# A change to a kernel

A Trainium2 kernel in Tile for eight cores. Each change is traced through the code before it is run; then its result is given, and at the end why.

## The inputs

From the reference program:

~~~python
D_MODEL = 1024
BATCH = 1
SEQ = 256
DEPTH = 1
HEAD_DIM = 64
N_HEADS_A = 8
N_KV_A = 2
GROUP_A = N_HEADS_A // N_KV_A
N_HEADS_B = 8
WINDOW = 128
WIN_BLOCK = 128
T5_BUCKETS = 32
T5_MAX_DIST = 128
GRID_W = 64
NA_ROWS = 8
NA_COLS = 16
PEER_HEADS = 8
PEER_KEYS = 128
N_EXPERTS = PEER_KEYS * PEER_KEYS
PEER_QDIM = 256
PEER_HALF = PEER_QDIM // 2
PEER_TOPK = 16
PEER_CHUNK = 128
EPS = 1e-6
NEG = -1e30
W_QA = N_HEADS_A * HEAD_DIM
W_KVA = N_KV_A * HEAD_DIM
W_B = N_HEADS_B * HEAD_DIM
D_MIX = W_QA + W_B
D_IN = W_QA + 2 * W_KVA + 3 * W_B
IN_SPLITS = [W_QA, W_QA + W_KVA, W_QA + 2 * W_KVA, W_QA + 2 * W_KVA + W_B, W_QA + 2 * W_KVA + 2 * W_B]
kernel_name = "hymba_window_natten_peer_block"
_drawn_inputs = setup_float32
def setup_float32(seed: int = 0) -> dict:
    key = jax.random.key(0)
    ks = jax.random.split(key, 20)
    f32 = jnp.float32
    D = D_MODEL
    nrm = lambda k, shape, s: jax.random.normal(k, shape, f32) * s
    return {
        "x": nrm(ks[0], (BATCH, SEQ, D), 1.0),
        "c": nrm(ks[1], (BATCH, D), 1.0),
        "w_ada": nrm(ks[2], (DEPTH, D, 6 * D), 0.5 * D ** -0.5),
        "b_ada": nrm(ks[3], (DEPTH, 6 * D), 0.02),
        "norm1_g": 1.0 + nrm(ks[4], (DEPTH, D), 0.02),
        "w_in": nrm(ks[5], (DEPTH, D, D_IN), D ** -0.5),
        "sink_a": nrm(ks[6], (DEPTH, N_HEADS_A), 0.5),
        "t5_table": nrm(ks[7], (T5_BUCKETS, N_HEADS_A), 0.3),
        "rpb_b": nrm(ks[8], (DEPTH, N_HEADS_B, 2 * NA_ROWS - 1, 2 * NA_COLS - 1), 0.3),
        "out_norm_a": 1.0 + nrm(ks[9], (DEPTH, W_QA), 0.02),
        "out_norm_b": 1.0 + nrm(ks[10], (DEPTH, W_B), 0.02),
        "w_out": nrm(ks[11], (DEPTH, D_MIX, D), D_MIX ** -0.5),
        "norm2_g": 1.0 + nrm(ks[12], (DEPTH, D), 0.02),
        "w_query": nrm(ks[13], (DEPTH, D, PEER_HEADS * PEER_QDIM), D ** -0.5),
        "sub_keys": nrm(ks[14], (DEPTH, PEER_HEADS, 2, PEER_KEYS, PEER_HALF), PEER_HALF ** -0.5),
        "u_experts": nrm(ks[15], (DEPTH, N_EXPERTS, D), D ** -0.5),
        "v_experts": nrm(ks[16], (DEPTH, N_EXPERTS, D), 1.0),
        "final_g": 1.0 + nrm(ks[17], (D,), 0.02),
    }
def setup_float32(seed=0):
    import zlib
    import numpy as np
    out = dict(_drawn_inputs(seed))
    spreads = {}
    factors = {'norm1_g': 4.043,
     'sink_a': 8.0,
     'out_norm_a': 57.817,
     'out_norm_b': 56.133,
     'final_g': 25.518,
     'norm2_g': 15.888}
    for name, (base, spread) in spreads.items():
        noise = np.random.default_rng([zlib.crc32(name.encode()), seed]).standard_normal(out[name].shape)
        drawn = base * np.exp(spread * noise) if base else spread * noise
        out[name] = __import__('jax').numpy.asarray(drawn.astype(out[name].dtype))
    for name, factor in factors.items():
        out[name] = (out[name] * factor).astype(out[name].dtype)
    return out
def setup_inputs():
    return {k: jnp.asarray(v).astype(jnp.bfloat16) for k, v in setup_float32(0).items()}
~~~

## The kernel

This version passes the check below.

~~~python
import math
import numpy as np
import ml_dtypes
import concourse.bass as bass
from concourse import mybir
from concourse.masks import make_identity
F32 = mybir.dt.float32
F32R = mybir.dt.float32r
BF = mybir.dt.bfloat16
I32 = mybir.dt.int32
AF = mybir.ActivationFunctionType
OP = mybir.AluOpType
AX = mybir.AxisListType
EPS = 1e-6
NEG = -1e30
SHARD = ("core_a", "core_b", "hbm")
GROUPS = [list(range(8))]
def input_shard_spec():
    return {
        "c": (None, SHARD),
        "w_ada": (None, SHARD, None),
        "w_query": (None, None, SHARD),
        "sub_keys": (None, SHARD, None, None, None),
        "u_experts": (None, SHARD, None),
        "v_experts": (None, SHARD, None),
        "t5_table": (None, SHARD),
        "sink_a": (None, SHARD),
        "rpb_b": (None, SHARD, None, None),
    }
def t5_onehot():
    rel = np.arange(-255, 256)
    n = np.abs(rel)
    nf = np.maximum(n, 1).astype(np.float32)
    large = 8 + (np.log(nf / np.float32(8)) / np.float32(math.log(16.0)) * np.float32(8)).astype(np.int32)
    large = np.minimum(large, 15)
    bucket = np.where(rel > 0, 16, 0) + np.where(n < 8, n, large)
    oh = np.zeros((33, 511), np.float32)
    oh[bucket, np.arange(511)] = 8.0
    oh[:32, n > 128] = 0.0
    oh[32, n > 128] = 1.0
    return oh.astype(ml_dtypes.bfloat16)
def window_mask():
    cq = np.arange(64)
    st = np.clip(cq - 8, 0, 48)
    ck = np.arange(64)
    ok = (ck[None] >= st[:, None]) & (ck[None] < st[:, None] + 16)
    m = np.where(ok, 0.0, NEG)
    return np.tile(m, (2, 4)).astype(ml_dtypes.bfloat16)
def const_b():
    blk = np.kron(np.eye(2), np.ones((64, 64)))
    iota = np.tile(np.arange(128), (128, 1))
    sel = np.zeros((128, 2, 32))
    for r in range(8):
        for i in range(16):
            for c in range(2):
                sel[r * 16 + i, c, c * 16 + i] = 1.0
    same_t = np.kron(np.ones((8, 8)), np.eye(16))
    rs8 = np.zeros((128, 128))
    for base in (0, 64):
        rs8[base:base + 8] = np.kron(np.eye(8), np.ones((1, 16)))
    parts = [blk, iota, sel.reshape(128, 64), same_t, rs8]
    return np.concatenate(parts, 1).astype(ml_dtypes.bfloat16)
def kernel(tc, ins, outs):
    nc = tc.nc
    out = outs[0]
    ET = mybir.EngineType
    PE, ACT, DVE, POOL, SP = nc.tensor, nc.scalar, nc.vector, nc.gpsimd, nc.sync
    def dep(later, earlier):
        tc.add_manual_dep(later.ins, earlier.ins.name,
                          mybir.DependencyInfo(mybir.DependencyClass.Sync, mybir.DependencyReason.DATA), reason="pace")
    def bc(ap, axis, n):
        a = ap.unsqueeze(axis)
        shp = list(a.shape)
        shp[axis] = n
        return a.to_broadcast(shp)
    def exchange(dst, src, **kw):
        with tc.collective(replica_groups=GROUPS, shared_outs=[dst], sems=1) as cc:
            (recv,) = cc.sems
            inc = cc.remote_dma_broadcast_einops(dst, src, remote_sem=recv, **kw)
            cc.wait_inc(recv, inc, acquire=[dst])
    with tc.sbuf_pool(name="sb", bufs=1) as sb, tc.psum_pool(name="pm", bufs=1) as pm, \
            tc.tile_pool(name="dr", bufs=1, space=bass.MemoryType.DRAM) as dr, \
            tc.manual_schedule(engines={ET.PE, ET.Activation, ET.DVE, ET.SP}):
        early_cm = tc.sbuf_pool(name="early", bufs=1)
        early = early_cm.__enter__()
        late = None
        def t(name, shape, dt=F32):
            return sb.tile(shape, dt, name=name)
        def te(name, shape, dt=F32):
            return early.tile(shape, dt, name=name)
        def tl(name, shape, dt=F32):
            return late.tile(shape, dt, name=name)
        def ps(bank, shape, dt=F32):
            return pm.tile(shape, dt, name=f"bank{bank}", tag=f"bank{bank}", bufs=1)
        c_sb = t("c_sb", [128, 1], BF)
        ACT.dma_start(out=c_sb[:], in_=ins["c"][:, :].rearrange("a p -> p a"))
        t5c = t("t5c", [32, 1], BF)
        ACT.dma_start(out=t5c[:], in_=ins["t5_table"][:, :])
        ACT.preload_act_table_set("natural_log_exp_and_others")
        x_sb = te("x_sb", [128, 2, 1024], BF)
        for u in range(2):
            SP.dma_start(out=x_sb[:, u], in_=ins["x"][0, u * 128:(u + 1) * 128, :])
        wadaA = te("wadaA", [128, 2048], BF)
        SP.dma_start(out=wadaA[:], in_=ins["w_ada"][0, :, 0:2048])
        oh_d = nc.inline_tensor(t5_onehot(), name="t5oh")
        oh = te("oh", [33, 511], BF)
        ACT.dma_start(out=oh[:], in_=oh_d[:, :])
        wz = t("wz", [128, 640], BF)
        DVE.memset(wz[:], 0.0)
        E = te("E", [64, 7, 127], BF)
        DVE.memset(E[:], 0.0)
        rp = te("rp", [64, 7, 31], BF)
        ACT.dma_start(out=rp[:], in_=ins["rpb_b"][0, :, 4:11, :].to_broadcast([64, 7, 31]))
        wm_d = nc.inline_tensor(window_mask(), name="wm_c")
        wmask = te("wmask", [128, 256], BF)
        vecs = t("vecs", [80, 128], BF)
        POOL.dma_start(out=vecs[0:48, :], in_=ins["b_ada"][0].rearrange("(a b) -> a b", b=128))
        POOL.dma_start(out=vecs[48:56, :], in_=ins["norm1_g"][0].rearrange("(a b) -> a b", b=128))
        ident_t = t("ident", [128, 128], BF)
        make_identity(nc, ident_t[:])
        ident = ident_t[:]
        sinkb = t("sinkb", [128, 1], BF)
        POOL.dma_start(out=sinkb[:], in_=ins["sink_a"][0:1, 0:1].to_broadcast([128, 1]))
        POOL.dma_start(out=wmask[:], in_=wm_d[:, :])
        vecs2 = t("vecs2", [96, 128], BF)
        pid = SP.partition_id()
        kv = pid // 4
        win = te("win", [128, 6, 8, 64], BF)
        W = ins["w_in"][0]
        def load_win(g, base, off):
            return SP.dma_start(out=win[:, g], in_=W[:, base:base + 512 if base in (0, 768, 1280, 1792) else base + 128]
                                .rearrange("(k p) n -> p k n", p=128)[:, :, bass.ds(off, 64)])
        load_win(1, 512, kv * 64)
        warm_ps = ps(7, [128, 512])
        def warm(n):
            for _ in range(n):
                PE.matmul(warm_ps[:], wz[:, 0:128], wz[:, 128:640], start=True, stop=True, skip_group_check=True)
        warm(8)
        t5w = te("t5w", [33, 128], BF)
        DVE.memset(t5w[:], NEG)
        eps = t("eps", [128, 1])
        DVE.memset(eps[:], EPS)
        ones_t = t("ones", [128, 128], BF)
        DVE.memset(ones_t[:], 1.0)
        ones = ones_t[:]
        class Ada:
            def __init__(self, name, w, n, bank, pa=None):
                self.n, self.name = n, name
                self.pa = ps(bank, [128, n, 2])[:] if pa is None else pa
                for m in range(n):
                    PE.matmul(self.pa[:, m, :], w[:, m * 128:(m + 1) * 128], chl[:], start=True, stop=True, skip_group_check=True)
            def send(self):
                self.a1 = t(self.name + "1", [128, self.n])
                self.sent = DVE.tensor_reduce(out=self.a1[:], in_=self.pa, axis=AX.X, op=OP.add)
                self.a8 = t(self.name + "8", [128, 8, self.n])
                exchange(self.a8[:], self.a1[:], repeat="R p f -> S p R f")
                return self
            def reduce(self):
                red = t(self.name + "r", [128, self.n])
                DVE.tensor_reduce(out=red[:], in_=self.a8[:].rearrange("p r n -> p n r"), axis=AX.X, op=OP.add)
                return red
        ss = t("ss", [128, 2, 2])
        sm = t("sm", [128, 2])
        rstd = t("rstd", [128, 2])
        junk = te("junk", [128, 512], BF)
        junk3 = te("junk3", [128, 512], BF)
        xT = [ps(b, [128, 2, 256]) for b in range(4)]
        dhl = {}
        t5s = te("t5s", [128, 511], BF)
        d5 = dr.tile([128 * 511 + 512], BF, name="d5")
        dE = dr.tile([64 * 889 + 1024], BF, name="dE")
        def sqx(u):
            ACT.activation(junk[:], x_sb[:, u, 0:512], AF.Square, accum_out=ss[:, u, 0:1])
            DVE.scalar_tensor_tensor(out=junk3[:], in0=x_sb[:, u, 512:1024], scalar=1.0, in1=x_sb[:, u, 512:1024], op0=OP.mult, op1=OP.mult,
                                     accum_out=ss[:, u, 1:2])
        def sumx(u):
            DVE.tensor_add(sm[:, u:u + 1], ss[:, u, 0:1], ss[:, u, 1:2])
            ACT.activation(rstd[:, u:u + 1], sm[:, u:u + 1], AF.Ln, scale=1.0 / 1024, bias=eps[:])
            ACT.activation(rstd[:, u:u + 1], rstd[:, u:u + 1], AF.Exp, scale=-0.5)
        def diag(u):
            dh = te(f"dh{u}", [128, 128], BF)
            dl = te(f"dl{u}", [128, 128], BF)
            DVE.tensor_scalar(out=dh[:], in0=ident, scalar1=rstd[:, u:u + 1], scalar2=None, op0=OP.mult)
            DVE.scalar_tensor_tensor(out=dl[:], in0=ident, scalar=rstd[:, u:u + 1], in1=dh[:], op0=OP.mult, op1=OP.subtract)
            dhl[u] = dh, dl
        def transpose_x(u):
            dh, dl = dhl[u]
            for k in range(8):
                o = xT[k // 2][:, k % 2, u * 128:(u + 1) * 128]
                PE.matmul(o, x_sb[:, u, k * 128:(k + 1) * 128], dh[:], start=True, stop=False)
                PE.matmul(o, x_sb[:, u, k * 128:(k + 1) * 128], dl[:], start=False, stop=True)
        pt5 = ps(5, [128, 511])
        ce = t("ce", [128, 1])
        cf1 = t("cf1", [128, 1])
        chl = t("chl", [128, 2], BF)
        DVE.tensor_scalar(out=ce[:], in0=c_sb[:], scalar1=-1.0, scalar2=80.0, op0=OP.mult, op1=OP.min)
        DVE.tensor_copy(cf1[:], c_sb[:])
        sqx(0)
        ACT.activation(ce[:], ce[:], AF.Exp)
        sumx(0)
        DVE.tensor_scalar(out=ce[:], in0=ce[:], scalar1=1.0, scalar2=None, op0=OP.add)
        DVE.reciprocal(ce[:], ce[:])
        DVE.tensor_scalar(out=chl[:, 0:1], in0=cf1[:], scalar1=ce[:], scalar2=None, op0=OP.mult)
        DVE.scalar_tensor_tensor(out=chl[:, 1:2], in0=cf1[:], scalar=ce[:], in1=chl[:, 0:1], op0=OP.mult, op1=OP.subtract)
        DVE.tensor_copy(t5w[0:32, :], t5c[:].to_broadcast([32, 128]))
        sqx(1)
        diag(0)
        load_win(0, 0, pid * 64)
        load_win(2, 768, pid * 64)
        load_win(3, 1280, pid * 64)
        adaA = Ada("adaA", wadaA, 16, 4)
        PE.matmul(pt5[:], t5w[:], oh[:], start=True, stop=True)
        ACT.copy(t5s[:], pt5[:])
        sumx(1)
        adaA.send()
        DVE.tensor_scalar(out=E[:, :, 48:79], in0=rp[:], scalar1=8.0, scalar2=None, op0=OP.mult)
        SP.dma_start(out=dE[0:64 * 889].rearrange("(p f) -> p f", f=889), in_=E[:].rearrange("p a b -> p (a b)"))
        SP.dma_start(out=d5[0:128 * 511].rearrange("(p f) -> p f", f=511), in_=t5s[:])
        diag(1)
        transpose_x(0)
        transpose_x(1)
        pv = ps(6, [128, 56], BF)
        PE.transpose(pv[:], vecs[0:56, :], ident[0:56, 0:56])
        vT = t("vT", [128, 56])
        DVE.tensor_copy(vT[:], pv[:])
        warm(4)
        iot = []
        lab_n = t("lab_n", [128, 256], I32)
        iot.append(POOL.iota(lab_n[:], [[0, 2], [1, 128]], base=0, channel_multiplier=0))
        lab_c = t("lab_c", [128, 70], I32)
        iot.append(POOL.iota(lab_c[:, 0:32], [[16, 2], [1, 16]], base=0, channel_multiplier=0))
        iot.append(POOL.iota(lab_c[:, 32:62], [[16, 6], [1, 5]], base=32, channel_multiplier=0))
        iot.append(POOL.iota(lab_c[:, 62:70], [[16, 8]], base=128, channel_multiplier=0))
        load_win(4, 640, kv * 64)
        load_win(5, 1792, pid * 64)
        cb_d = nc.inline_tensor(const_b(), name="cb_c")
        cb = t("cb", [128, 576], BF)
        SP.dma_start(out=cb[:], in_=cb_d[:, :])
        xo = te("xo", [32, 1024], BF)
        for v in range(2):
            SP.dma_start(out=xo[16 * v:16 * v + 16, :], in_=ins["x"][0, bass.ds(pid * 16 + 128 * v, 16), :])
        SP.dma_start(out=vecs2[0:8, :], in_=ins["norm2_g"][0].rearrange("(a b) -> a b", b=128))
        SP.dma_start(out=vecs2[8:16, 0:64], in_=ins["out_norm_a"][0].rearrange("(a b) -> a b", b=64))
        SP.dma_start(out=vecs2[8:16, 64:128], in_=ins["out_norm_b"][0].rearrange("(a b) -> a b", b=64))
        SP.dma_start(out=vecs2[64:72, :], in_=ins["final_g"].rearrange("(a b) -> a b", b=128))
        bbx = te("bbx", [128, 2, 508], BF)
        bax = te("bax", [128, 2, 256], BF)
        d5v = d5[127:127 + 128 * 510].rearrange("(p f) -> p f", f=510)
        SP.dma_start(out=bax[:], in_=bass.AP(tensor=d5v.tensor, offset=d5v.offset, ap=[[510, 128], [128, 2], [1, 256]]))
        ba = [bax[:, 1 - u, :] for u in range(2)]
        for r2 in range(2):
            o = (1 - r2) * 127 + 63
            dEv = dE[o:o + 64 * 888].rearrange("(p f) -> p f", f=888)
            SP.dma_start(out=bbx[r2 * 64:r2 * 64 + 64],
                         in_=bass.AP(tensor=dEv.tensor, offset=dEv.offset, ap=[[888, 64], [254, 2], [1, 508]]))
        wadaB = te("wadaB", [128, 3072], BF)
        SP.dma_start(out=wadaB[:, 0:1536], in_=ins["w_ada"][0, :, 2048:3584])
        SP.dma_start(out=wadaB[:, 1536:3072], in_=ins["w_ada"][0, :, 3584:5120])
        blk, iota, sel = cb[:, 0:128], cb[:, 128:256], cb[:, 256:320]
        chain = []
        def paced(i, d=3):
            chain.append(i)
            if len(chain) > d:
                dep(chain[-1], chain[-1 - d])
            return i
        wout = te("wout", [128, 8, 1024], BF)
        wo_src = ins["w_out"][0].rearrange("(h r p) n -> h p r n", h=2, p=64)
        for c4 in range(4):
            for h in range(2):
                cs = slice(c4 * 256, (c4 + 1) * 256)
                paced(SP.dma_start(out=wout[h * 64:(h + 1) * 64, :, cs], in_=wo_src[h][:, :, cs]), 4)
        U = [sb.tile([128, 1024], BF, name=f"U{i}", tag="UV", bufs=20) for i in range(16)]
        V = [sb.tile([128, 1024], BF, name=f"V{i}", tag="UV", bufs=20) for i in range(16)]
        def load_u(i, d):
            return paced(SP.dma_start(out=U[i][:], in_=ins["u_experts"][0, i * 128:(i + 1) * 128, :]), d)
        for i in range(2):
            load_u(i, 4)
        wq = t("wq", [128, 8, 256], BF)
        wq_src = ins["w_query"][0].rearrange("(k p) n -> p k n", p=128)
        for h in range(2):
            paced(SP.dma_start(out=wq[:, 4 * h:4 * h + 4], in_=wq_src[:, 4 * h:4 * h + 4]), 4)
        sk = t("sk", [128, 2, 128], BF)
        paced(SP.dma_start(out=sk[:], in_=ins["sub_keys"][0, 0].rearrange("s n c -> n s c")), 4)
        load_u(2, 4)
        load_u(3, 3)
        wadaC = t("wadaC", [128, 1024], BF)
        held = [load_u(4, 3)]
        for i in range(5, 16):
            load_u(i, 3)
        paced(SP.dma_start(out=wadaC[:], in_=ins["w_ada"][0, :, 5120:6144]))
        for i in range(16):
            paced(SP.dma_start(out=V[i][:], in_=ins["v_experts"][0, i * 128:(i + 1) * 128, :]))
        winr = te("winr", [128, 8, 384], F32R)
        def cast(g, eng):
            dst = (0, 2, 1, 3, 4, 5)[g]
            return (eng.copy if eng is ACT else eng.tensor_copy)(winr[:, :, dst * 64:(dst + 1) * 64], win[:, g])
        cast(1, POOL)
        casts = [cast(0, POOL), cast(2, POOL)]
        sink8 = te("sink8", [128, 1], BF)
        DVE.tensor_scalar(out=sink8[:], in0=sinkb[:], scalar1=8.0, scalar2=None, op0=OP.mult)
        adaT = t("adaT", [128, 6, 8])
        adaf = adaT[:].rearrange("p g k -> p (g k)")
        sh1, sc1, ga1, sh2, sc2, ga2 = (adaT[:, g, :] for g in range(6))
        redA = adaA.reduce()
        DVE.tensor_add(adaf[:, 0:16], redA[:], vT[:, 0:16])
        G1 = t("G1", [128, 8])
        DVE.scalar_tensor_tensor(out=G1[:], in0=sc1, scalar=1.0, in1=vT[:, 48:56], op0=OP.add, op1=OP.mult)
        hT = te("hT", [128, 8, 256], F32R)
        korder = (0, 2, 1, 3, 4, 6, 5, 7)
        for k in range(8):
            src = xT[k // 2][:, k % 2, :]
            if (k // 2) % 2 == 0:
                ACT.activation(hT[:, k, :], src, AF.Identity, scale=G1[:, k:k + 1], bias=sh1[:, k:k + 1])
            else:
                DVE.tensor_scalar(out=hT[:, k, :], in0=src, scalar1=G1[:, k:k + 1], scalar2=sh1[:, k:k + 1], op0=OP.mult, op1=OP.add)
        casts += [cast(3, POOL), cast(4, POOL), cast(5, POOL)]
        for c_ in casts:
            dep(c_, adaA.sent)
        pq = ps(5, [128, 256])
        warm(2)
        pkk = ps(6, [128, 256])
        p4 = ps(4, [128, 512])
        pvv = p4[:, 0:256].rearrange("p (u d) -> p u d", u=2)
        for j, k in enumerate(korder):
            PE.matmul(pq[:], winr[:, k, 0:128], hT[:, k, :], start=(j == 0), stop=(j == 7))
            PE.matmul(pkk[:], winr[:, k, 128:256], hT[:, k, :], start=(j == 0), stop=(j == 7))
        qT = te("qT", [128, 256], F32R)
        kT = te("kT", [128, 256], F32R)
        bb = te("bb", [128, 2, 256], BF)
        ACT.copy(qT[:], pq[:])
        DVE.tensor_copy(kT[:], pkk[:])
        for u in range(2):
            DVE.tensor_tensor(out=bb[:, u, :].rearrange("p (r c) -> p r c", c=64), in0=bbx[:, 1 - u, :].rearrange("p (r c) -> p r c", c=127)[:, :, 0:64],
                              in1=wmask[:].rearrange("p (r c) -> p r c", c=64), op=OP.add)
        def vproj(u):
            for j, k in enumerate(korder):
                PE.matmul(pvv[:, u, :], hT[:, k, u * 128:(u + 1) * 128], winr[:, k, 256:384], start=(j == 0), stop=(j == 7))
        order = [(u, X) for X in (0, 1) for u in range(2)]
        sps = {}
        for n, (u, X) in enumerate(order):
            sps[X, u] = ps(n, [128, 257 if X == 0 else 256])
        for X in range(2):
            for u in range(2):
                s = sps[X, u]
                bias = ba[u] if X == 0 else bb[:, u, :]
                if X == 0:
                    PE.matmul(s[:, 256:257], ident, sink8[:], start=True, stop=False, skip_group_check=True)
                PE.matmul(s[:, 0:256], ident, bias, start=(X == 1), stop=False, skip_group_check=True)
            for u in range(2):
                PE.matmul(sps[X, u][:, 0:256], qT[X * 64:X * 64 + 64, u * 128:(u + 1) * 128], kT[X * 64:X * 64 + 64, :],
                          start=False, stop=True, skip_group_check=True)
        vproj(0)
        vproj(1)
        adaB = Ada("adaB", wadaB, 24, None, p4[:, 256:304].rearrange("p (n c) -> p n c", c=2))
        v_sb = t("v_sb", [128, 2, 128], BF)
        zs, pfs, pbs = {}, {}, {}
        def soft_a(u, X):
            mx = t(f"mx{X}{u}", [128, 1])
            DVE.reduce_max(mx[:], sps[X, u][:], axis=AX.X)
            DVE.tensor_scalar(out=mx[:], in0=mx[:], scalar1=-0.125, scalar2=None, op0=OP.mult)
            W_ = 257 if X == 0 else 256
            p = te(f"p{X}{u}", [128, 257])
            z = t(f"z{X}{u}", [128, 1])
            ACT.activation(p[:, 0:W_], sps[X, u][:], AF.Exp, bias=mx[:], scale=0.125, accum_out=z[:])
            zs[X, u], pfs[X, u] = z, p
        pT = [ps(6, [128, 2, 256], BF), ps(5, [128, 2, 256], BF)]
        def soft_b(u, X):
            z, p = zs[X, u], pfs[X, u]
            DVE.reciprocal(z[:], z[:])
            pb = te(f"pb{X}{u}", [128, 256], BF)
            DVE.tensor_scalar(out=pb[:], in0=p[:, 0:256], scalar1=z[:], scalar2=None, op0=OP.mult)
            for kc in range(2):
                PE.transpose(pT[X][:, kc, u * 128:(u + 1) * 128], pb[:, kc * 128:(kc + 1) * 128], ident)
        pTs = [te(f"pTs{X}", [128, 2, 256], BF) for X in range(2)]
        soft_a(0, 0)
        soft_a(1, 0)
        soft_a(0, 1)
        soft_a(1, 1)
        adaB.send()
        soft_b(0, 0)
        warm(1)
        soft_b(1, 0)
        warm(1)
        soft_b(0, 1)
        soft_b(1, 1)
        ACT.copy(v_sb[:], pvv)
        ACT.copy(pTs[0][:], pT[0][:])
        po = ps(0, [128, 256])
        DVE.tensor_copy(pTs[1][:], pT[1][:])
        for X in range(2):
            for kc in range(2):
                PE.matmul(po[X * 64:X * 64 + 64, :], v_sb[:, kc, X * 64:X * 64 + 64], pTs[X][:, kc, :], start=(kc == 0), stop=(kc == 1))
        oT = t("oT", [128, 8, 32], BF)
        DVE.tensor_copy(oT[:].rearrange("p s (u i) -> p u s i", u=2), po[:].rearrange("p (u s i) -> p u s i", u=2, i=16))
        mT = t("mT", [128, 8, 32], BF)
        exchange(mT[:], oT[:], rearrange="R p S f -> S p R f")
        pv2 = ps(5, [128, 16], BF)
        PE.transpose(pv2[:], vecs2[0:16, :], ident[0:16, 0:16])
        vT2 = t("vT2", [128, 16])
        DVE.tensor_copy(vT2[:], pv2[:])
        onorm = vT2[:, 8:16]
        pxo = ps(2, [128, 8, 32], BF)
        for k in range(8):
            PE.transpose(pxo[:, k, :], xo[:, k * 128:(k + 1) * 128], ident[0:32, 0:32])
        prf = ps(6, [128, 128])
        PE.matmul(prf[:], cb[64:72, 448:576], vecs2[64:72, :], start=True, stop=True)
        fgn = t("fgn", [128, 128])
        samet = t("samet", [128, 128])
        onesr = t("onesr", [128, 128], F32R)
        xoT = t("xoT", [128, 8, 32])
        ACT.copy(xoT[:], pxo[:])
        identf_t = t("identf", [128, 128])
        ACT.copy(identf_t[:], ident)
        identf = identf_t[:]
        ACT.copy(fgn[:], prf[:])
        NPRE = 4
        UT = t("UT", [128, 16, 8, 128], BF)
        gz = t("gz", [128, 16, 2, 128], BF)
        def ut(n, eng):
            pu = ps((7, 0, 1, 3)[n] if n < NPRE else (3, 7)[n % 2], [128, 8, 128], BF)
            for k in range(8):
                PE.transpose(pu[:, k, :], U[n][:, k * 128:(k + 1) * 128], ident)
            if eng is None:
                return pu
            (ACT.copy if eng is ACT else DVE.tensor_copy)(UT[:, n], pu[:])
        warm(3)
        sq = t("sq", [128, 8, 32], BF)
        DVE.tensor_mul(sq[:], mT[:], mT[:])
        mo = t("mo", [128, 8, 32])
        DVE.tensor_mul(mo[:], mT[:], bc(onorm, 2, 32))
        pss = ps(3, [128, 32])
        for r in range(8):
            PE.matmul(pss[:], blk, sq[:, r, :], start=(r == 0), stop=(r == 7))
        rn = t("rn", [128, 32])
        ACT.activation(rn[:], pss[:], AF.Ln, scale=1.0 / 512, bias=eps[:])
        ACT.activation(rn[:], rn[:], AF.Exp, scale=-0.5)
        mx_ = t("mixed", [128, 8, 32], BF)
        DVE.tensor_mul(mx_[:], mo[:], bc(rn[:], 1, 8))
        px1 = [ps(4, [128, 4, 32]), ps(5, [128, 4, 32])]
        for dk in range(8):
            for r in range(8):
                PE.matmul(px1[dk // 4][:, dk % 4, :], wout[:, r, dk * 128:(dk + 1) * 128], mx_[:, r, :], start=(r == 0), stop=(r == 7))
        redB = adaB.reduce()
        DVE.tensor_add(adaf[:, 16:40], redB[:], vT[:, 16:40])
        G2 = t("G2", [128, 8])
        DVE.scalar_tensor_tensor(out=G2[:], in0=sc2, scalar=1.0, in1=vT2[:, 0:8], op0=OP.add, op1=OP.mult)
        x1 = t("x1", [128, 8, 32])
        sq2 = t("sq2", [128, 8, 32], BF)
        hg = t("hg", [128, 8, 32])
        ps2 = ps(6, [128, 32])
        hv = [slice(0, 4), slice(4, 8)]
        for h in hv:
            DVE.tensor_mul(x1[:, h], px1[h.start // 4][:], bc(ga1[:, h], 2, 32))
            DVE.tensor_add(x1[:, h], x1[:, h], xoT[:, h])
            ACT.activation(sq2[:, h], x1[:, h], AF.Square)
        pu1 = ut(0, None)
        for r in range(8):
            PE.matmul(ps2[:], ones, sq2[:, r, :], start=(r == 0), stop=(r == 7))
        DVE.tensor_mul(hg[:], x1[:], bc(G2[:], 2, 32))
        rn2 = t("rn2", [128, 32])
        ACT.activation(rn2[:], ps2[:], AF.Ln, scale=1.0 / 1024, bias=eps[:])
        ACT.activation(rn2[:], rn2[:], AF.Exp, scale=-0.5)
        ACT.copy(UT[:, 0], pu1[:])
        DVE.tensor_mul(hg[:], hg[:], bc(rn2[:], 1, 8))
        h2 = t("h2", [128, 8, 32], BF)
        for h_ in held:
            dep(h_, DVE.tensor_add(h2[:], hg[:], bc(sh2, 2, 32)))
        h2a = t("h2a", [128, 8, 8, 32], BF)
        exchange(h2a[:], h2[:], repeat="R p k t -> S p R k t")
        def h2u(k):
            return h2a[:, :, k, :].rearrange("p r (u i) -> p u r i", u=2)
        early_cm.__exit__(None, None, None)
        late_cm = tc.sbuf_pool(name="late", bufs=1, reuse_waits="tile")
        late = late_cm.__enter__()
        def zz_(n2):
            pz = ps(n2 % 2, [128, 2, 256])
            for nn in range(2):
                for k in range(8):
                    PE.matmul(pz[:, nn, :], UT[:, 2 * n2 + nn, k, :], h2u(k), start=(k == 0), stop=(k == 7))
            ACT.activation(gz[:, 2 * n2:2 * n2 + 2].rearrange("p n u t -> p (n u t)"), pz[:].rearrange("p n t -> p (n t)"), AF.Gelu_apprx_tanh)
        pk = ps(6, [128, 2, 128], BF)
        for s in range(2):
            PE.transpose(pk[:, s, :], sk[:, s, :], ident)
        kTs = t("kTs", [128, 2, 128], F32R)
        DVE.tensor_copy(kTs[:], pk[:])
        ut(1, DVE)
        ut(2, ACT)
        ut(3, DVE)
        ACT.preload_act_table_set("gelu_apprx_tanh_and_others")
        pqq = [ps(5, [128, 2, 128]), ps(6, [128, 2, 128])]
        sc_ps = [ps(4, [128, 256]), ps(2, [128, 256])]
        qs = [t(f"qs{u}", [128, 2, 128], F32R) for u in range(2)]
        def qmm(u, s):
            for k in range(8):
                PE.matmul(pqq[u][:, s, :], wq[:, k, s * 128:(s + 1) * 128], h2a[:, :, k, u * 16:(u + 1) * 16], start=(k == 0), stop=(k == 7))
        def smm(u):
            for s in range(2):
                PE.matmul(sc_ps[u][:, s * 128:(s + 1) * 128], qs[u][:, s, :], kTs[:, s, :], start=True, stop=True)
        qmm(0, 0)
        qmm(0, 1)
        DVE.tensor_copy(qs[0][:], pqq[0][:])
        qmm(1, 0)
        smm(0)
        qmm(1, 1)
        ACT.copy(qs[1][:], pqq[1][:])
        iotaX = t("iotaX", [128, 128, 16], BF)
        POOL.tensor_copy(iotaX[:], bc(iota, 2, 16))
        Ls, Os, Grs = {}, {}, {}
        tk = {}
        def topk_a(u):
            se = t(f"se{u}", [128, 256])
            DVE.scalar_tensor_tensor(out=se[:].bitcast(I32), in0=sc_ps[u][:].bitcast(I32), scalar=-128, in1=lab_n[:],
                                     op0=OP.bitwise_and, op1=OP.bitwise_or)
            vv = t(f"vv{u}", [128, 2, 16])
            row = [se[:, s * 128:(s + 1) * 128] for s in range(2)]
            for s in range(2):
                DVE.max(out=vv[:, s, 0:8], in_=row[s])
            for s in range(2):
                DVE.match_replace(out=row[s], in_to_replace=vv[:, s, 0:8], in_values=row[s], imm_value=-3.0e38)
            for s in range(2):
                DVE.max(out=vv[:, s, 8:16], in_=row[s])
            cd = t(f"cd{u}", [128, 70])
            a, b = vv[:, 0, :], vv[:, 1, :]
            DVE.tensor_tensor(out=cd[:, 0:32].rearrange("p (i j) -> p i j", i=2), in0=bc(a[:, 0:2], 2, 16), in1=bc(b, 1, 2), op=OP.add)
            DVE.tensor_tensor(out=cd[:, 32:62].rearrange("p (i j) -> p i j", i=6), in0=bc(a[:, 2:8], 2, 5), in1=bc(b[:, 0:5], 1, 6), op=OP.add)
            DVE.tensor_tensor(out=cd[:, 62:70], in0=a[:, 8:16], in1=b[:, 0:1].to_broadcast([128, 8]), op=OP.add)
            iv = t(f"iv{u}", [128, 2, 16], I32)
            DVE.tensor_scalar(out=iv[:], in0=vv[:].bitcast(I32), scalar1=127, scalar2=None, op0=OP.bitwise_and)
            DVE.scalar_tensor_tensor(out=cd[:].bitcast(I32), in0=cd[:].bitcast(I32), scalar=-256, in1=lab_c[:],
                                     op0=OP.bitwise_and, op1=OP.bitwise_or)
            ivb = t(f"ivb{u}", [128, 2, 16], BF)
            POOL.tensor_copy(ivb[:], iv[:])
            vk = t(f"vk{u}", [128, 16])
            DVE.max(out=vk[:, 0:8], in_=cd[:])
            DVE.match_replace(out=cd[:], in_to_replace=vk[:, 0:8], in_values=cd[:], imm_value=-3.0e38)
            nm = t(f"nm{u}", [128, 1])
            DVE.tensor_scalar(out=nm[:], in0=vk[:, 0:1], scalar1=-0.5, scalar2=None, op0=OP.mult)
            DVE.max(out=vk[:, 8:16], in_=cd[:])
            tk[u] = vk, nm, vv, ivb
        def topk_t(u):
            vk, nm, vv, ivb = tk[u]
            th = t(f"th{u}", [128, 16])
            ACT.activation(th[:], vk[:], AF.Tanh, bias=nm[:], scale=0.5)
            tk[u] = vk, nm, vv, ivb, th
        def topk_b(u):
            vk, nm, vv, ivb, th = tk[u]
            ij = t(f"ij{u}", [128, 2, 16], I32)
            DVE.tensor_scalar(out=ij[:, 0, :], in0=vk[:].bitcast(I32), scalar1=255, scalar2=4, op0=OP.bitwise_and, op1=OP.logical_shift_right)
            DVE.tensor_scalar(out=ij[:, 1, :], in0=vk[:].bitcast(I32), scalar1=15, scalar2=None, op0=OP.bitwise_and)
            ijb = t(f"ijb{u}", [128, 2, 16], BF)
            DVE.tensor_copy(ijb[:], ij[:])
            L = t(f"L{u}", [128, 48], BF)
            eq = t(f"eq{u}", [128, 2, 16, 16], BF)
            lab_i = iota[:, 0:16]
            for s in range(2):
                DVE.tensor_tensor(out=eq[:, s], in0=bc(ijb[:, s, :], 2, 16), in1=bc(lab_i, 1, 16), op=OP.is_equal)
            for s in range(2):
                DVE.tensor_tensor(out=eq[:, s], in0=eq[:, s], in1=bc(ivb[:, s, :], 1, 16), op=OP.mult)
            with nc.allow_low_precision("integers below 128 are exact in bf16"):
                DVE.tensor_reduce(out=L[:, 0:32].rearrange("p (s k) -> p s k", s=2), in_=eq[:], axis=AX.X, op=OP.add)
            dn = t(f"dn{u}", [128, 16])
            DVE.tensor_scalar(out=dn[:], in0=th[:], scalar1=-1.0, scalar2=1.0, op0=OP.mult, op1=OP.add)
            DVE.reciprocal(dn[:], dn[:])
            zz = t(f"zz{u}", [128, 1])
            ex = t(f"ex{u}", [128, 16])
            DVE.scalar_tensor_tensor(out=ex[:], in0=th[:], scalar=1.0, in1=dn[:], op0=OP.add, op1=OP.mult, accum_out=zz[:])
            DVE.reciprocal(zz[:], zz[:])
            DVE.tensor_scalar(out=L[:, 32:48], in0=ex[:], scalar1=zz[:], scalar2=None, op0=OP.mult)
            Lr = t(f"Lr{u}", [16, 3, 8, 16], BF)
            exchange(Lr[:], L[:].rearrange("p (q k) -> p q k", q=3), rearrange="R (S i) q k -> S i q R k")
            Ls[u] = Lr
        def lists_a(u):
            pl = ps(4, [128, 48], BF)
            for qn in range(3):
                PE.transpose(pl[:, qn * 16:(qn + 1) * 16], Ls[u][:, qn].rearrange("i r k -> i (r k)"), ident[0:16, 0:16])
            tk[u] = pl
        def lists_b(u):
            scs = t(f"scs{u}", [128, 48], BF)
            DVE.tensor_copy(scs[:], tk[u][:])
            O1 = Os[u, 1] = tl(f"O1{u}", [128, 128, 16], BF)
            O2 = Os[u, 2] = tl(f"O2{u}", [128, 128, 16], BF)
            DVE.tensor_tensor(out=O2[:], in0=iotaX[:], in1=bc(scs[:, 16:32], 1, 128), op=OP.is_equal)
            DVE.tensor_tensor(out=O2[:], in0=O2[:], in1=bc(scs[:, 32:48], 1, 128), op=OP.mult)
            DVE.tensor_tensor(out=O1[:], in0=iotaX[:], in1=bc(scs[:, 0:16], 1, 128), op=OP.is_equal)
        def gates(u):
            O1, O2 = Os[u, 1], Os[u, 2]
            Gs = tl(f"Gs{u}", [128, 8, 16, 16], BF)
            gview = Gs[:].rearrange("p s n i -> p i (s n)")
            for q4 in range(4):
                pG = ps((5, 6, 2, 4)[q4], [128, 4, 128])
                for ii in range(4):
                    i = q4 * 4 + ii
                    PE.matmul(pG[:, ii, :], O2[:, :, i], O1[:, :, i], start=True, stop=True)
                ACT.copy(gview[:, q4 * 4:q4 * 4 + 4, :], pG[:])
            Gr = tl(f"Gr{u}", [128, 8, 16, 16], BF)
            exchange(Gr[:], Gs[:], rearrange="R p S n i -> S p R n i")
            Grs[u] = Gr
        def uts(*ns):
            for n in ns:
                ut(n, ACT)
        x1p = t("x1p", [128, 2, 8, 16])
        g2d = tl("g2d", [128, 8, 128], F32R)
        g2b = tl("g2b", [128, 1024])
        uts(4, 5)
        zz_(0)
        smm(1)
        topk_a(0)
        topk_t(0)
        topk_b(0)
        uts(6, 7)
        zz_(1)
        topk_a(1)
        uts(8, 9)
        zz_(2)
        topk_t(1)
        topk_b(1)
        adaC = Ada("adaC", wadaC, 8, 2).send()
        uts(10, 11)
        zz_(3)
        lists_a(0)
        uts(12, 13)
        lists_b(0)
        zz_(4)
        uts(14, 15)
        lists_a(1)
        redC = adaC.reduce()
        DVE.tensor_add(adaf[:, 40:48], redC[:], vT[:, 40:48])
        zz_(5)
        gates(0)
        lists_b(1)
        ACT.copy(onesr[:], ones)
        ACT.copy(samet[:], cb[:, 320:448])
        zz_(6)
        DVE.tensor_tensor(out=g2d[:], in0=bc(identf, 1, 8), in1=bc(ga2, 2, 128), op=OP.mult)
        DVE.tensor_copy(x1p[:], x1[:].rearrange("p k (u i) -> p u k i", u=2))
        gates(1)
        zz_(7)
        for h in range(2):
            pgb = ps((4, 6)[h], [128, 512])
            PE.matmul(pgb[:], onesr[:], g2d[:, 4 * h:4 * h + 4].rearrange("p k c -> p (k c)"), start=True, stop=True)
            ACT.copy(g2b[:, h * 512:(h + 1) * 512], pgb[:])
        ACT.preload_act_table_set("natural_log_exp_and_others")
        AT = [tl(f"AT{u}", [128, 16, 8, 16], BF) for u in range(2)]
        py = [[ps(3, [128, 512]), ps(7, [128, 512])], [ps(0, [128, 512])]]
        pyq = [ps(1, [128, 256]), ps(6, [128, 256])]
        yr = []
        def mix(u, n0):
            DVE.tensor_tensor(out=AT[u][:, n0:n0 + 4], in0=gz[:, n0:n0 + 4, u, :].rearrange("p n (r i) -> p n r i", r=8),
                              in1=Grs[u][:, :, n0:n0 + 4, :].rearrange("p r n i -> p n r i"), op=OP.mult)
        def ymm(u, n0, halves=(0, 1)):
            for dh_ in halves:
                for n in range(n0, n0 + 4):
                    PE.matmul(py[u][dh_][:], AT[u][:, n].rearrange("p r i -> p (r i)"), V[n][:, dh_ * 512:(dh_ + 1) * 512],
                              start=(n == 0), stop=(n == 15))
        def ymq(q, n0):
            for n in range(n0, n0 + 4):
                PE.matmul(pyq[q][:], AT[1][:, n].rearrange("p r i -> p (r i)"), V[n][:, 512 + q * 256:768 + q * 256],
                          start=(n == 0), stop=(n == 15))
        ysb = [tl(f"ysb{u}", [128, 1024], BF) for u in range(2)]
        def evac(u, h):
            cs = slice(h * 512, (h + 1) * 512)
            DVE.tensor_mul(ysb[u][:, cs], py[u][h][:], g2b[:, cs])
        def send(u):
            yrr = tl(f"yrr{u}", [128, 1024], BF)
            exchange(yrr[:], ysb[u][:], rearrange="R (S i) f -> S (R i) f")
            yr.append(yrr)
        pyr = {}
        def tail_x(u):
            pyr[u] = ps((2, 4)[u], [128, 128])
            for g in range(4):
                PE.matmul(pyr[u][32 * g:32 * g + 32, :], x1p[:, u, 2 * g:2 * g + 2, :].rearrange("p c i -> p (c i)"), identf,
                          start=True, stop=False, skip_group_check=True)
        def tail_a(u):
            for g in range(4):
                for c in range(2):
                    PE.matmul(pyr[u][32 * g:32 * g + 32, :], sel[:, c * 32:(c + 1) * 32], yr[u][:, (2 * g + c) * 128:(2 * g + c + 1) * 128],
                              start=False, stop=(c == 1), skip_group_check=True)
            s3 = t(f"s3{u}", [128, 1])
            junk2 = tl(f"junk2{u}", [128, 128])
            ACT.activation(junk2[:], pyr[u][:], AF.Square, accum_out=s3[:])
            tk["s3", u] = s3
        def tail_b(u):
            p3 = ps(5, [128, 1])
            PE.matmul(p3[:], samet[:], tk["s3", u][:], start=True, stop=True)
            r3 = t(f"r3{u}", [128, 1])
            ACT.activation(r3[:], p3[:], AF.Ln, scale=1.0 / 1024, bias=eps[:])
            ACT.activation(r3[:], r3[:], AF.Exp, scale=-0.5)
            on = tl(f"on{u}", [128, 128], BF)
            DVE.scalar_tensor_tensor(out=on[:], in0=pyr[u][:], scalar=r3[:], in1=fgn[:], op0=OP.mult, op1=OP.mult)
            oa = tl(f"oa{u}", [128, 8, 128], BF)
            exchange(oa[:], on[:], repeat="R (k i) f -> S (R i) k f", sizes={"k": 8})
            SP.dma_start(out=out[0, u * 128:(u + 1) * 128, :], in_=oa[:].rearrange("p k f -> p (k f)"))
        for n4 in range(4):
            mix(0, 4 * n4)
        for n4 in range(4):
            ymm(0, 4 * n4)
        for n4 in range(4):
            mix(1, 4 * n4)
        evac(0, 0)
        evac(0, 1)
        send(0)
        tail_x(0)
        ymm(1, 0, (0,))
        ymm(1, 4, (0,))
        for q in range(2):
            ymq(q, 0)
        tail_a(0)
        for q in range(2):
            ymq(q, 4)
        tail_b(0)
        for q in range(2):
            ymq(q, 8)
        ymm(1, 8, (0,))
        ymm(1, 12, (0,))
        evac(1, 0)
        for q in range(2):
            ymq(q, 12)
            DVE.tensor_mul(ysb[1][:, 512 + q * 256:768 + q * 256], pyq[q][:], g2b[:, 512 + q * 256:768 + q * 256])
        send(1)
        tail_x(1)
        tail_a(1)
        tail_b(1)
        late_cm.__exit__(None, None, None)
~~~

## The check

Each version is built for the chip and then run in the instruction-level simulator with its race detector on. The run must end, and the outputs must be finite and agree with the reference within bounds. A version can fail by a data race, a semaphore race, a deadlock, NaN or inf, wrong values, a read of memory that it has not written, or a refusal by the build. The simulator fills memory that was never written with NaN and refuses most reads of bytes that still belong to an earlier tile. Tile gives a tile its slot at its first write; tiles of one tag take their slots in the order in which the code first writes them, while other ready work may be reordered; a deadlock over slots is found when the kernel is built.

## Change 1, to the kernel above

~~~diff
--- before.py
+++ after.py
@@ -207,22 +207,24 @@
         diag(0)
         load_win(0, 0, pid * 64)
         load_win(2, 768, pid * 64)
-        load_win(3, 1280, pid * 64)
         adaA = Ada("adaA", wadaA, 16, 4)
         PE.matmul(pt5[:], t5w[:], oh[:], start=True, stop=True)
+        pv = ps(6, [128, 56], BF)
+        PE.transpose(pv[:], vecs[0:56, :], ident[0:56, 0:56])
+        vT = t("vT", [128, 56])
         ACT.copy(t5s[:], pt5[:])
         sumx(1)
         adaA.send()
+        dep(load_win(3, 1280, pid * 64), adaA.sent)
         DVE.tensor_scalar(out=E[:, :, 48:79], in0=rp[:], scalar1=8.0, scalar2=None, op0=OP.mult)
         SP.dma_start(out=dE[0:64 * 889].rearrange("(p f) -> p f", f=889), in_=E[:].rearrange("p a b -> p (a b)"))
         SP.dma_start(out=d5[0:128 * 511].rearrange("(p f) -> p f", f=511), in_=t5s[:])
         diag(1)
+        DVE.tensor_copy(vT[:], pv[:])
+        sink8 = te("sink8", [128, 1], BF)
+        DVE.tensor_scalar(out=sink8[:], in0=sinkb[:], scalar1=8.0, scalar2=None, op0=OP.mult)
         transpose_x(0)
         transpose_x(1)
-        pv = ps(6, [128, 56], BF)
-        PE.transpose(pv[:], vecs[0:56, :], ident[0:56, 0:56])
-        vT = t("vT", [128, 56])
-        DVE.tensor_copy(vT[:], pv[:])
         warm(4)
         iot = []
         lab_n = t("lab_n", [128, 256], I32)
@@ -235,14 +237,6 @@
         load_win(5, 1792, pid * 64)
         cb_d = nc.inline_tensor(const_b(), name="cb_c")
         cb = t("cb", [128, 576], BF)
-        SP.dma_start(out=cb[:], in_=cb_d[:, :])
-        xo = te("xo", [32, 1024], BF)
-        for v in range(2):
-            SP.dma_start(out=xo[16 * v:16 * v + 16, :], in_=ins["x"][0, bass.ds(pid * 16 + 128 * v, 16), :])
-        SP.dma_start(out=vecs2[0:8, :], in_=ins["norm2_g"][0].rearrange("(a b) -> a b", b=128))
-        SP.dma_start(out=vecs2[8:16, 0:64], in_=ins["out_norm_a"][0].rearrange("(a b) -> a b", b=64))
-        SP.dma_start(out=vecs2[8:16, 64:128], in_=ins["out_norm_b"][0].rearrange("(a b) -> a b", b=64))
-        SP.dma_start(out=vecs2[64:72, :], in_=ins["final_g"].rearrange("(a b) -> a b", b=128))
         bbx = te("bbx", [128, 2, 508], BF)
         bax = te("bax", [128, 2, 256], BF)
         d5v = d5[127:127 + 128 * 510].rearrange("(p f) -> p f", f=510)
@@ -256,6 +250,14 @@
         wadaB = te("wadaB", [128, 3072], BF)
         SP.dma_start(out=wadaB[:, 0:1536], in_=ins["w_ada"][0, :, 2048:3584])
         SP.dma_start(out=wadaB[:, 1536:3072], in_=ins["w_ada"][0, :, 3584:5120])
+        SP.dma_start(out=cb[:], in_=cb_d[:, :])
+        xo = te("xo", [32, 1024], BF)
+        for v in range(2):
+            SP.dma_start(out=xo[16 * v:16 * v + 16, :], in_=ins["x"][0, bass.ds(pid * 16 + 128 * v, 16), :])
+        SP.dma_start(out=vecs2[0:8, :], in_=ins["norm2_g"][0].rearrange("(a b) -> a b", b=128))
+        SP.dma_start(out=vecs2[8:16, 0:64], in_=ins["out_norm_a"][0].rearrange("(a b) -> a b", b=64))
+        SP.dma_start(out=vecs2[8:16, 64:128], in_=ins["out_norm_b"][0].rearrange("(a b) -> a b", b=64))
+        SP.dma_start(out=vecs2[64:72, :], in_=ins["final_g"].rearrange("(a b) -> a b", b=128))
         blk, iota, sel = cb[:, 0:128], cb[:, 128:256], cb[:, 256:320]
         chain = []
         def paced(i, d=3):
@@ -268,24 +270,24 @@
         for c4 in range(4):
             for h in range(2):
                 cs = slice(c4 * 256, (c4 + 1) * 256)
-                paced(SP.dma_start(out=wout[h * 64:(h + 1) * 64, :, cs], in_=wo_src[h][:, :, cs]), 4)
+                paced(SP.dma_start(out=wout[h * 64:(h + 1) * 64, :, cs], in_=wo_src[h][:, :, cs]), 4 if c4 < 2 else 3)
         U = [sb.tile([128, 1024], BF, name=f"U{i}", tag="UV", bufs=20) for i in range(16)]
         V = [sb.tile([128, 1024], BF, name=f"V{i}", tag="UV", bufs=20) for i in range(16)]
         def load_u(i, d):
             return paced(SP.dma_start(out=U[i][:], in_=ins["u_experts"][0, i * 128:(i + 1) * 128, :]), d)
         for i in range(2):
-            load_u(i, 4)
+            load_u(i, 3)
         wq = t("wq", [128, 8, 256], BF)
         wq_src = ins["w_query"][0].rearrange("(k p) n -> p k n", p=128)
         for h in range(2):
-            paced(SP.dma_start(out=wq[:, 4 * h:4 * h + 4], in_=wq_src[:, 4 * h:4 * h + 4]), 4)
+            paced(SP.dma_start(out=wq[:, 4 * h:4 * h + 4], in_=wq_src[:, 4 * h:4 * h + 4]), 3)
         sk = t("sk", [128, 2, 128], BF)
-        paced(SP.dma_start(out=sk[:], in_=ins["sub_keys"][0, 0].rearrange("s n c -> n s c")), 4)
-        load_u(2, 4)
-        load_u(3, 3)
+        paced(SP.dma_start(out=sk[:], in_=ins["sub_keys"][0, 0].rearrange("s n c -> n s c")), 3)
+        for i in range(2, 5):
+            load_u(i, 3)
         wadaC = t("wadaC", [128, 1024], BF)
-        held = [load_u(4, 3)]
-        for i in range(5, 16):
+        held = [load_u(5, 3)]
+        for i in range(6, 16):
             load_u(i, 3)
         paced(SP.dma_start(out=wadaC[:], in_=ins["w_ada"][0, :, 5120:6144]))
         for i in range(16):
@@ -296,8 +298,6 @@
             return (eng.copy if eng is ACT else eng.tensor_copy)(winr[:, :, dst * 64:(dst + 1) * 64], win[:, g])
         cast(1, POOL)
         casts = [cast(0, POOL), cast(2, POOL)]
-        sink8 = te("sink8", [128, 1], BF)
-        DVE.tensor_scalar(out=sink8[:], in0=sinkb[:], scalar1=8.0, scalar2=None, op0=OP.mult)
         adaT = t("adaT", [128, 6, 8])
         adaf = adaT[:].rearrange("p g k -> p (g k)")
         sh1, sc1, ga1, sh2, sc2, ga2 = (adaT[:, g, :] for g in range(6))
@@ -329,9 +329,6 @@
         bb = te("bb", [128, 2, 256], BF)
         ACT.copy(qT[:], pq[:])
         DVE.tensor_copy(kT[:], pkk[:])
-        for u in range(2):
-            DVE.tensor_tensor(out=bb[:, u, :].rearrange("p (r c) -> p r c", c=64), in0=bbx[:, 1 - u, :].rearrange("p (r c) -> p r c", c=127)[:, :, 0:64],
-                              in1=wmask[:].rearrange("p (r c) -> p r c", c=64), op=OP.add)
         def vproj(u):
             for j, k in enumerate(korder):
                 PE.matmul(pvv[:, u, :], hT[:, k, u * 128:(u + 1) * 128], winr[:, k, 256:384], start=(j == 0), stop=(j == 7))
@@ -339,7 +336,7 @@
         sps = {}
         for n, (u, X) in enumerate(order):
             sps[X, u] = ps(n, [128, 257 if X == 0 else 256])
-        for X in range(2):
+        def scores(X):
             for u in range(2):
                 s = sps[X, u]
                 bias = ba[u] if X == 0 else bb[:, u, :]
@@ -349,8 +346,10 @@
             for u in range(2):
                 PE.matmul(sps[X, u][:, 0:256], qT[X * 64:X * 64 + 64, u * 128:(u + 1) * 128], kT[X * 64:X * 64 + 64, :],
                           start=False, stop=True, skip_group_check=True)
+        scores(0)
         vproj(0)
         vproj(1)
+        scores(1)
         adaB = Ada("adaB", wadaB, 24, None, p4[:, 256:304].rearrange("p (n c) -> p n c", c=2))
         v_sb = t("v_sb", [128, 2, 128], BF)
         zs, pfs, pbs = {}, {}, {}
@@ -374,6 +373,9 @@
         pTs = [te(f"pTs{X}", [128, 2, 256], BF) for X in range(2)]
         soft_a(0, 0)
         soft_a(1, 0)
+        for u in range(2):
+            DVE.tensor_tensor(out=bb[:, u, :].rearrange("p (r c) -> p r c", c=64), in0=bbx[:, 1 - u, :].rearrange("p (r c) -> p r c", c=127)[:, :, 0:64],
+                              in1=wmask[:].rearrange("p (r c) -> p r c", c=64), op=OP.add)
         soft_a(0, 1)
         soft_a(1, 1)
         adaB.send()
@@ -413,11 +415,11 @@
         ACT.copy(identf_t[:], ident)
         identf = identf_t[:]
         ACT.copy(fgn[:], prf[:])
-        NPRE = 4
+        NPRE = 5
         UT = t("UT", [128, 16, 8, 128], BF)
         gz = t("gz", [128, 16, 2, 128], BF)
         def ut(n, eng):
-            pu = ps((7, 0, 1, 3)[n] if n < NPRE else (3, 7)[n % 2], [128, 8, 128], BF)
+            pu = ps((7, 0, 1, 3, 7)[n] if n < NPRE else (3, 7)[n % 2], [128, 8, 128], BF)
             for k in range(8):
                 PE.transpose(pu[:, k, :], U[n][:, k * 128:(k + 1) * 128], ident)
             if eng is None:
@@ -486,6 +488,7 @@
         ut(1, DVE)
         ut(2, ACT)
         ut(3, DVE)
+        ut(4, ACT)
         ACT.preload_act_table_set("gelu_apprx_tanh_and_others")
         pqq = [ps(5, [128, 2, 128]), ps(6, [128, 2, 128])]
         sc_ps = [ps(4, [128, 256]), ps(2, [128, 256])]
@@ -601,9 +604,9 @@
         x1p = t("x1p", [128, 2, 8, 16])
         g2d = tl("g2d", [128, 8, 128], F32R)
         g2b = tl("g2b", [128, 1024])
-        uts(4, 5)
         zz_(0)
         smm(1)
+        uts(5)
         topk_a(0)
         topk_t(0)
         topk_b(0)
~~~

### Trace

1. The diff, in order.
- `load_win(3, ...)` moves after `adaA.send()` with `dep(..., adaA.sent)`: SP queue, `win[:, 3]`.
- `pv`/`vT` and `sink8` move earlier: bank 6, `vecs`, `sinkb`.
- The loads of `cb`, `xo` and `vecs2` move below the `wadaB` loads on SP.
- Pacing distances change; the held load moves from U4 to U5.
- The two DVE adds that fill `bb` leave the spot after `kT` and reappear after `soft_a(1, 0)`.
- The score loop becomes `scores(X)`, called for 0, then `vproj`, then for 1: banks 0 to 3, 4.
- `NPRE` becomes 5 with `ut(4, ACT)` on bank 7; `uts(4, 5)` becomes `uts(5)` after `smm(1)`.

2. `load_win(3)`. Could the new dependency close a cycle? `adaA.sent` is the DVE `tensor_reduce` over bank 4, which needs `wadaA`, loaded first on SP, and `chl`, made from ACT and DVE work on `c_sb`. Nothing there needs `win[:, 3]` or any later SP load. Its reader `cast(3, POOL)` comes later and itself depends on `adaA.sent`. No cycle.

3. `pv`. It is bank 6's first tile, written by `PE.transpose` of `vecs[0:56, :]`, whose two POOL loads (0:48 and 48:56) are issued at the top, and `ident` is made there too. The next bank-6 tile, `pkk`, is first written after `DVE.tensor_copy(vT[:], pv[:])` in code order, so the slot is released by that copy. On PE the transpose sits after the `pt5` matmul and before `transpose_x(0)`, and it needs nothing from either. `vT` is written before `redA` is added to it. `sink8` reads `sinkb`, loaded near the top by POOL; its readers in `scores(0)` come much later. Closed by those lines.

4. `cb`, `xo`, `vecs2` loads. Are any read before the new position? `blk, iota, sel` are only views. The readers are `pv2` (vecs2[0:16]), `pxo` (xo), `prf` (cb, vecs2[64:72]) and later, all below in code. The SP loads ahead of them are `bax` and `bbx`, which wait for `d5` and `dE`, and `wadaB`; those need `t5s` and `E`, made by DVE and ACT with no need of `cb`. It closes.

5. Pacing and held load. `paced(i, d)` adds a dependency of the newest on the load d back, always an earlier SP instruction, so the edges point backwards. The loads ahead of U5 are eight `wout`, U0, U1, two `wq`, `sk`, U2, U3, U4. `held = [load_u(5, 3)]` waits for the DVE add into `h2`. Does that add need anything behind U5 on SP? It needs `hg`, `sh2`, `px1`, hence `wout`, and `ut(0, None)`, which precedes `ps2` on PE, hence U0. All are ahead of U5. `wadaC` and the V tiles stand behind, and their readers come after the exchange. UV slots: 20 buffers, 32 tiles; U0 to U15 and V0 to V3 fit, and later V tiles wait for transposes of U that precede their use. `ut(4)` reads U4, which is now not held. No cycle appears.

6. Bank 7 and `ut(4, ACT)`. The tuple `(7, 0, 1, 3, 7)[4]` is 7. The first bank 7 tiles in code order: `warm_ps`, `pu1` of `ut(0)`, `ut(4)`, `uts(5)`. `pu1` is read by `ACT.copy(UT[:, 0], pu1[:])`, which is issued well before `ut(4)`. Thereafter n = 5 gives 7, n = 6 gives 3. Bank 3: `ut(3)`, then 6. `UT[:, 4]` is written before `zz_(2)` reads n = 4 and 5, and 5 is written after `zz_(0)` but before `zz_(2)`. `zz_(0)` reads only UT 0 and 1. Its banks are 0 and 1, which `ut(1)`, `ut(2)` used and whose evacuations precede it. Closed.

7. `scores(0)`. For u = 0, 1 it takes banks 0 and 1 (order (0,0),(1,0)). Column 256 comes from `sink8` with `start=True`, then `ba[u]` is added with `start=False`: the clear bits are set only on column 256, so columns 0 to 255 are overwritten. The product of q and k then accumulates. Same sequence as before; `ba` views `bax`, loaded from `d5`. The `vproj` calls use bank 4, distinct from 0 to 3. Good.

8. `scores(1)`. The bias line is `bias = ba[u] if X == 0 else bb[:, u, :]`, then `PE.matmul(s[:, 0:256], ident, bias, start=(X == 1), ...)`. Who writes `bb` before this? Its writers are now

`for u in range(2): DVE.tensor_tensor(out=bb[:, u, :]...)`

placed after `soft_a(0, 0)` and `soft_a(1, 0)`. In code, `scores(1)` is called right after `vproj(1)`, above `adaB = Ada(...)`, and both `soft_a` calls come still later. A search for another writer: `bb = te("bb", ...)` allocates only; the old loop after `DVE.tensor_copy(kT[:], pkk[:])` is deleted. So `bb` has no write traced before its read.

9. Could the definition be deferred, so that the call comes later? No: `scores(1)` is an immediate call, and PE and DVE are under `manual_schedule`, so their instructions keep the code's order. Could the dependency tracking still place the DVE add first? Dependencies come from access history in code order: the read has no earlier write, so PE waits for none; the later write gets a write-after-read edge behind the matmul, which pushes it the wrong way. For u = 0 the PE reads `bb[:, 0, :]`, 256 bf16 per partition on 128 partitions, none written; for u = 1 likewise. The tile has not even received its slot, since the slot goes with the first write.

10. Result of that read: the bytes are either NaN fill or an earlier tile's. The `early` pool is the first of its kind and `bb` is its only tile of that name, so never-written memory is the natural case. NaN in scores would follow in `soft_a(0, 1)`, but the read itself comes first.

11. Forecast. Everything else traced closes: the SP reordering, the pacing, bank 6 and bank 7 reuse. The fault is certain on every schedule: the bias matmul of `scores(1)` takes `bb` ahead of both adds that fill it. The expected first failure is a read of memory not yet written, ahead of NaN in the outputs.

Verdict before the run: it reads memory that it has not written, or goes out of bounds (chance of passing: 3 in 100).

### Result

The version read memory that it had not written, or went out of bounds.

~~~text
concourse.bass_interp.WorkerFailure: Worker process crashed during simulation: 1 (exit code 1), 2 (exit code 1), 3 (exit code 1), 4 (exit code 1), 5 (exit code 1), 6 (exit code 1), 7 (exit code 1), 8 (exit code 1)
Worker 1 raised RuntimeError: Attempt to read data for sbuf tensor bb_424 (id: 90) accessed memory that's uninitialized
(The other workers' errors are in this exception's `raised`, and on stderr.)
~~~

## Trying a fix

Steps 8 and 9 found this fault: the message's sbuf tensor `bb_424` is `bb`, uninitialized when `scores(1)` reads it. A repair must trace both adds first; moving `scores(1)` and `adaB` below them keeps the new DVE order and PE's order.

~~~diff
--- before.py
+++ after.py
@@ -350,6 +350,4 @@
         vproj(0)
         vproj(1)
-        scores(1)
-        adaB = Ada("adaB", wadaB, 24, None, p4[:, 256:304].rearrange("p (n c) -> p n c", c=2))
         v_sb = t("v_sb", [128, 2, 128], BF)
         zs, pfs, pbs = {}, {}, {}
@@ -377,4 +375,6 @@
             DVE.tensor_tensor(out=bb[:, u, :].rearrange("p (r c) -> p r c", c=64), in0=bbx[:, 1 - u, :].rearrange("p (r c) -> p r c", c=127)[:, :, 0:64],
                               in1=wmask[:].rearrange("p (r c) -> p r c", c=64), op=OP.add)
+        scores(1)
+        adaB = Ada("adaB", wadaB, 24, None, p4[:, 256:304].rearrange("p (n c) -> p n c", c=2))
         soft_a(0, 1)
         soft_a(1, 1)
~~~

Both adds into `bb` now precede the bias matmuls, which wait for them, and `soft_a(0, 1)` still follows the scores. The two earlier `soft_a` calls read only banks 0 and 1, so no cycle arises; `adaB` stays after `vproj` in bank 4 and before its send. What remains is a fault the first read hid, perhaps in the held U5 load or bank 7 reuse. Both traced closed, so a pass is likely. Chance of passing: 88 in 100.

The patched version passed the check.

The pass confirms that `bb` was the fault and that no second one lay behind it for this check; the patched version was not run on a chip. The patch cures the fault and keeps all of the change: only the tracing moves, and PE and DVE keep the order the change gave them.

## Why change 1 failed

The deciding rule comes from the code and the description of Tile: dependencies follow the access history in traced order, and under `manual_schedule` PE and DVE keep that order. Before the change both adds stood after `DVE.tensor_copy(kT[:], pkk[:])`, above the score loop, so the bias matmuls waited for them.

The check that stopped the run is the simulator's; without it the matmul would add whatever bytes lie there to the scores, and the softmax of X = 1 would be wrong. Not run.

The trace in hindsight. The forecast of the trace was right, and step 8 decided it. Step 9 adds why no wait helps.

Step 7 is badly worded, not wrong in its result, in "the clear bits are set only on column 256, so columns 0 to 255 are overwritten". The PSUM page of the Trainium skill says a `first_mm` matmul clears the bits of the whole bank on the quadrants it writes, then sets them on its own column, 256. Columns 0 to 255 are overwritten because their bits were cleared. The conclusion stands.

Step 10 left open fill or an earlier tile's bytes; the run settled on memory never written. Three details are false but decide nothing. Step 2 has `wadaA` "loaded first on SP", but the two `x_sb` loads are issued on SP before it. Step 6 gives `zz_(0)` banks 0 and 1, but `ps(n2 % 2, ...)` gives it bank 0 alone, and bank 1 goes to `zz_(1)`. Step 10 calls `early` "the first of its kind", but `sb` is opened before it with the same `tc.sbuf_pool`.

The first version was built, so it met no deadlock over slots, but its run stopped at the bias matmul of `scores(1)`, so it did not test what steps 4 to 6 say of later work. The patched version keeps those changes and passed, which agrees with their conclusions that the SP order, the pacing, the held U5 load and the reuse of bank 7 close.

To carry over. When a block that fills a tile is moved below other code in a Tile kernel, find every call that reads the tile, including calls of a newly made function such as `scores`, and check that the write is still traced first.
